# A change to a kernel

A Trainium2 kernel in raw Bass. Each change is traced through the code before it is run; then its result is given, and at the end why.

## The inputs

From the reference program:

~~~python
D_MODEL = 1024
BATCH = 1
SEQ = 256
DEPTH = 2
N_A_LAYERS = DEPTH // 2
N_B_LAYERS = DEPTH - N_A_LAYERS
N_DENSE = (DEPTH + 1) // 2
N_MOE = DEPTH // 2
NORM_EPS = 1e-6
MLSTM_HEADS = 4
MLSTM_DQK = D_MODEL // (2 * MLSTM_HEADS)
MLSTM_DV = D_MODEL // MLSTM_HEADS
MLSTM_CHUNK = 64
MLSTM_PROJ = MLSTM_HEADS * (2 * MLSTM_DQK + 2 * MLSTM_DV + 2)
MLSTM_SPLITS = (MLSTM_HEADS * MLSTM_DQK,
                2 * MLSTM_HEADS * MLSTM_DQK,
                2 * MLSTM_HEADS * MLSTM_DQK + MLSTM_HEADS * MLSTM_DV,
                2 * MLSTM_HEADS * MLSTM_DQK + 2 * MLSTM_HEADS * MLSTM_DV,
                2 * MLSTM_HEADS * MLSTM_DQK + 2 * MLSTM_HEADS * MLSTM_DV + MLSTM_HEADS)
ATT_HEADS = 8
ATT_KV_HEADS = 2
HEAD_DIM = D_MODEL // ATT_HEADS
MOBA_BLOCK = 256
MOBA_TOPK = 3
QUERY_BLOCK = 128
ROPE_THETA = 500000.0
ROT_DIM = HEAD_DIM // 4
D_FF = 2816
N_EXPERTS = 8
TOP_K_EXPERTS = 2
D_EXPERT = 3584
kernel_name = 'yoco_mlstm_moba_moe_block'
def setup_inputs(seed: int = 0) -> dict:
    key = jax.random.key(seed)
    ks = jax.random.split(key, 20)
    f32 = jnp.float32
    def w(k, shape, fan_in):
        return jax.random.normal(k, shape, f32) * (fan_in ** -0.5)
    def g(k, shape):
        return 1.0 + 0.02 * jax.random.normal(k, shape, f32)
    x = jax.random.normal(ks[0], (BATCH, SEQ, D_MODEL), f32)
    b_i = 0.1 * jax.random.normal(ks[3], (N_A_LAYERS, MLSTM_HEADS), f32)
    b_f = jnp.linspace(3.0, 6.0, MLSTM_HEADS, dtype=f32)[None, :] + 0.1 * jax.random.normal(ks[4], (N_A_LAYERS, MLSTM_HEADS), f32)
    return {
        'x': x,
        'mlstm_norm': g(ks[1], (N_A_LAYERS, D_MODEL)),
        'mlstm_w_in': w(ks[2], (N_A_LAYERS, D_MODEL, MLSTM_PROJ), D_MODEL),
        'mlstm_b_if': jnp.stack([b_i, b_f], axis=1),
        'mlstm_out_norm': g(ks[5], (N_A_LAYERS, MLSTM_HEADS * MLSTM_DV)),
        'mlstm_w_out': w(ks[6], (N_A_LAYERS, MLSTM_HEADS * MLSTM_DV, D_MODEL), MLSTM_HEADS * MLSTM_DV),
        'ffn_norm': g(ks[7], (DEPTH, D_MODEL)),
        'dense_w_gu': w(ks[8], (N_DENSE, D_MODEL, 2 * D_FF), D_MODEL),
        'dense_w_down': w(ks[9], (N_DENSE, D_FF, D_MODEL), D_FF),
        'moe_router': w(ks[10], (N_MOE, D_MODEL, N_EXPERTS), D_MODEL),
        'moe_w_gu': w(ks[11], (N_MOE, N_EXPERTS, D_MODEL, 2 * D_EXPERT), D_MODEL),
        'moe_w_down': w(ks[12], (N_MOE, N_EXPERTS, D_EXPERT, D_MODEL), D_EXPERT),
        'kv_norm': g(ks[13], (D_MODEL,)),
        'kv_w': w(ks[14], (D_MODEL, 2 * ATT_KV_HEADS * HEAD_DIM), D_MODEL),
        'moba_norm': g(ks[15], (N_B_LAYERS, D_MODEL)),
        'moba_w_q': w(ks[16], (N_B_LAYERS, D_MODEL, ATT_HEADS * HEAD_DIM), D_MODEL),
        'moba_w_o': w(ks[17], (N_B_LAYERS, ATT_HEADS * HEAD_DIM, D_MODEL), ATT_HEADS * HEAD_DIM),
        'final_norm': g(ks[18], (D_MODEL,)),
    }
def setup_inputs(seed=0):
    import zlib
    import numpy as np
    out = dict(_drawn_inputs(seed))
    spreads = {}
    factors = {'kv_norm': 3.171, 'moba_norm': 3.458, 'final_norm': 2.904}
    for name, (base, spread) in spreads.items():
        noise = np.random.default_rng([zlib.crc32(name.encode()), seed]).standard_normal(out[name].shape)
        drawn = base * np.exp(spread * noise) if base else spread * noise
        out[name] = __import__('jax').numpy.asarray(drawn.astype(out[name].dtype))
    for name, factor in factors.items():
        out[name] = (out[name] * factor).astype(out[name].dtype)
    return out
~~~

## The kernel

This version passes the check below. Parts that the changes do not touch are left out, as marked.

~~~python
from contextlib import ExitStack
import concourse.bass as bass
from concourse import mybir
ALU = mybir.AluOpType
ACT = mybir.ActivationFunctionType
F32 = mybir.dt.float32
F32R = mybir.dt.float32r
I32 = mybir.dt.int32
AX = mybir.AxisListType.X
P = 128
EPS = 1e-6
FAR = 1e30
D = 1024
S = 256
TT = S // P
KT = D // P
MH, MK, MV = 4, 128, 256
# ... lines 18 to 51 left out
PV_BANK = [(0, 7), (1, 2), (3, 4), (5, 6)]
# ... lines 53 to 57 left out
def yoco_block(nc, x_in, mlstm_norm, w_in, b_if, out_norm, w_out, ffn_norm, w_gu, w_down, router,
               e_gu, e_down, kv_norm, kv_w, moba_norm, w_q, w_o, final_norm, rope, out):
    with ExitStack() as ctx:
        def sem(name):
            return ctx.enter_context(nc.semaphore(name))
        def keep(name, shape, dt=F32):
            return ctx.enter_context(nc.sbuf_tensor(name, shape, dt))
        raw = keep("raw", [P, RAW, UNIT])
        wh = keep("wh", [P, SPL, UNIT], F32R)
        wl = keep("wl", [P, SPL, UNIT], F32R)
        x = keep("x", [P, TT, D])
        xr = keep("xr", [P, TT, D])
        xh = keep("xh", [P, KT, S], F32R)
        xl = keep("xl", [P, KT, S], F32R)
        ident = keep("ident", [P, P])
        ones = keep("ones", [P, P])
        onerow = keep("onerow", [MH, S])
        zero = keep("zero", [P, 512], F32R)
        before = keep("before", [P, P])
        late_st = keep("late_st", [P, S])
        late_ts = keep("late_ts", [P, S])
        iota_s = keep("iota_s", [P, SLOTS])
        iota_e = keep("iota_e", [P, TT, NE])
        iota_e8 = keep("iota_e8", [P, TT, NE])
        sel = keep("sel", [MH, MH, P])
        grows = keep("grows", [48, P])
        gains = keep("gains", [P, 48])
        cs = keep("cs", [P, TT, 2, HALF])
        bif = keep("bif", [MH, 2])
        ss = keep("ss", [P, TT])
# ... lines 88 to 93 stand in the diff
        gmoe = keep("gmoe", [P, D])
        phase = ExitStack()
        def sb(name, shape, dt=F32):
            return phase.enter_context(nc.sbuf_tensor(name, shape, dt))
        graw = sb("graw", [P, KT, 2 * MH])
        gh = sb("gh", [P, KT, 2 * MH], F32R)
        gl = sb("gl", [P, KT, 2 * MH], F32R)
        qT = sb("qT", [P, MH, S])
        kT = sb("kT", [P, MH, S])
        v = sb("v", [P, TT, MH, MV + 1])
        sigo = sb("sigo", [P, TT, D])
        gsb = sb("gsb", [P, TT, 2 * MH])
        rows = sb("rows", [MH, 9, S])
        cols = sb("cols", [P, 4, MH])
        enm = sb("enm", [P, TT, MH])
        E = sb("E", [P, MH, 384])
        den = sb("den", [P, TT, MH])
        rden = sb("rden", [P, TT, MH])
# ... lines 112 to 117 stand in the diff
        f_h = sb("f_h", [P, TT, FC])
        f_hth = sb("f_hth", [P, 2, S], F32R)
        f_htl = sb("f_htl", [P, 2, S], F32R)
        phase.close()
        yh2 = sb("yh2", [P, KT, S], F32R)
        yl2 = sb("yl2", [P, KT, S], F32R)
        kvs = sb("kvs", [P, TT, 2 * KVH * HD])
        aqT = sb("aqT", [P, AH, S])
        akT = sb("akT", [P, KVH, S])
        tmp = sb("tmp", [P, 4, TT, AH, HALF])
# ... lines 128 to 135 left out
        xrh = sb("xrh", [P, TT, D], F32R)
        xrl = sb("xrl", [P, TT, D], F32R)
# ... lines 138 to 146 left out
        ywh = sb("ywh", [SLOTS, D], F32R)
        ywl = sb("ywl", [SLOTS, D], F32R)
# ... lines 149 to 171 left out
        ps = [ctx.enter_context(nc.psum_tensor(f"ps{b}", [P, 512], F32)) for b in range(8)]
# ... lines 173 to 176 left out
        x_here = sem("x_here")
        gn_here = sem("gn_here")
# ... lines 179 to 183 left out
        gains_ready = sem("gains_ready")
        nrm_a = sem("nrm_a")
        nrm_d = sem("nrm_d")
        xr0 = sem("xr0")
# ... lines 188 to 196 left out
        v_one = sem("v_one")
# ... lines 198 to 206 left out
        r_done = sem("r_done")
        z_t = sem("z_t")
        z_cols = sem("z_cols")
        e_nm = sem("e_nm")
        m_bc = sem("m_bc")
        d_done = sem("d_done")
        e_done = sem("e_done")
        s_mm = sem("s_mm")
        p_done = sem("p_done")
        pv_done = sem("pv_done")
# ... lines 217 to 222 stand in the diff
        f_mul = sem("f_mul")
        f_t = sem("f_t")
        f_hi = sem("f_hi")
        f_lo = sem("f_lo")
        kv_out = sem("kv_out")
        aq_out = sem("aq_out")
        k_rope = sem("k_rope")
        q_rope = sem("q_rope")
        k_t = sem("k_t")
        q_t = sem("q_t")
# ... lines 233 to 287 left out
        block = ctx.enter_context(nc.Block())
        @block.sync
        def _(sp):
            def load(n, i, dst, src, after=None):
                if after is not None:
                    sp.wait_ge(lo_split, after)
                sp.dma_start(dst, src).then_inc(raw_full[i % RAW], 16)
            def free(n):
                return n - RAW + 1 if n >= RAW else None
            def load_kn(n, w, col, half, step=None):
                src = rows512(w)[:, 4 * half:4 * half + 4, col:col + 512]
                load(n, n, kn(raw, n % RAW), src, free(n))
            for t in range(TT):
                sp.dma_start(x[:, t, :], x_v[:, t, :]).then_inc(x_here, 16)
            sp.wait_ge(gn_here, 16 * 6)
            for j in range(6):
                for half in range(2):
                    load_kn(U_IN + 2 * j + half, w_in[0], 512 * j, half)
            for j in range(2):
                for half in range(2):
                    load_kn(U_OUT + 2 * j + half, w_out[0], 512 * j, half)
            def ffn_gu(i, after, col):
                sp.wait_ge(lo_split, after)
                sp.dma_start(kc(raw, i % RAW), rows512(w_gu[0])[:, :, bass.ds(col, FC)]
                             ).then_inc(raw_full[i % RAW], 16)
            def ffn_down(i, after, row):
                src = w_down[0][bass.ds(row, FC), :].rearrange("(k p) n -> p k n", p=P)
                sp.wait_ge(lo_split, after)
                sp.dma_start(fn(raw, i % RAW), src).then_inc(raw_full[i % RAW], 16)
            ffn_gu(U_FFN, U_FFN - RAW + 1, 0)
            ffn_gu(U_FFN + 1, U_FFN + 1 - RAW + 1, FF)
            with sp.Fori(0, (NFC - 1) // 2) as it:
# ... lines 320 to 333 left out
            def load_expert(e, q, first, last):
                gu = e_gu[0].rearrange("e (k p) n -> e p k n", p=P)
                dn = e_down[0].rearrange("e (k p) n -> e p k n", p=P)
                for i in range(first, last):
# ... lines 338 to 345 left out
                    sp.wait_ge(lo_split, q * UE + (n - RAW + 1))
                    sp.dma_start(dst, src).then_inc(raw_full[n % RAW], 16)
            with sp.Fori(0, NE) as e:
                load_expert(e, e, 0, UE)
            load_expert(0, NE, 0, 2)
            sp.wait_ge(flag_set, 1)
            over = sp.value_load(flag[0:1, 0:1], min_val=0, max_val=S)
            with sp.If(over > SLOTS):
                load_expert(0, NE, 2, UE)
                with sp.Fori(1, NE) as e:
                    load_expert(e, e + NE, 0, UE)
                load_expert(0, 2 * NE, 0, 2)
            for t in range(TT):
                sp.wait_ge(fin, t + 1)
                sp.dma_start(out_v[:, t, :], xr[:, t, :]).then_inc(stored, 16)
            sp.wait_ge(stored, 16 * TT)
# ... lines 362 to 384 left out
            pool.iota(iota_e8[:], pattern=[[0, TT], [1, NE]], base=NE, channel_multiplier=0,
                      allow_small_or_imprecise_dtypes=True).then_inc(pool_ready, 1)
        @block.scalar
        def _(act):
            def split(i, c=0):
                act.wait_ge(raw_full[i % RAW], 16 * c + 16 * (i // RAW + 1))
                if i >= SPL:
                    act.wait_ge(unit_done, RAW * c + (i - SPL + 1))
                act.activation(wh[:, i % SPL, :], raw[:, i % RAW, :], ACT.Copy).then_inc(hi_split, 1)
            def norm_square(i, tile0):
# ... lines 395 to 401 stand in the diff
                act.activation(dst[:, c, :], ps[TURN_BANKS[k][c // 2]][:, c % 2 * S:c % 2 * S + S], ACT.Copy,
                               scale=gains[:, 8 * gain + c:8 * gain + c + 1]).then_inc(x_hi, 1)
            def turn(k, gain, pairs):
                for m in pairs:
                    act.wait_ge(x_turned, 4 * k + m + 1)
                    turn_hi(k, 2 * m, xh, gain)
                    turn_hi(k, 2 * m + 1, xh, gain)
            for k, g in enumerate([mlstm_norm[0], out_norm[0], ffn_norm[0], kv_norm, moba_norm[0],
                                   ffn_norm[1]]):
                act.dma_start(grows[8 * k:8 * k + 8, :], g.rearrange("(k p) -> k p", p=P)).then_inc(gn_here, 16)
            act.dma_start(graw[:], rows512(w_in[0])[:, :, 3072:3080]).then_inc(c_here, 16)
            act.dma_start(bif[:], b_if[0].rearrange("b h -> h b"), allow_slow_non_contiguous=True).then_inc(c_here, 16)
            act.dma_start(cs[:], rope.rearrange("(t p) c h -> p t c h", p=P)).then_inc(c_here, 16)
            act.wait_ge(v_one, 1)
# ... lines 416 to 422 stand in the diff
            split(0)
            split(1)
            act.wait_ge(c_here, 16 * 3)
            act.activation(gh[:], graw[:], ACT.Copy).then_inc(g_hi, 1)
            split(2)
            split(3)
            act.dma_start(rt[:], rows512(router[0])).then_inc(c_late, 16)
            act.dma_start(gmoe[:], ffn_norm[1].partition_broadcast(P)).then_inc(c_late, 16)
            act.dma_start(gfin[:], final_norm.partition_broadcast(P)).then_inc(c_late, 16)
            act.wait_ge(unit_done, 2)
            for h in range(MH):
                act.activation(qT[:, h, :], ps[h][:, 0:S], ACT.Copy).then_inc(q_out, 1)
            split(4)
            split(5)
            split(6)
            split(7)
            act.wait_ge(unit_done, 6)
            act.activation(v[:, 0, 0:2, 0:MV], ps[1][:].rearrange("p (h n) -> p h n", h=2), ACT.Copy).then_inc(va_out, 1)
            act.wait_ge(r_abs, 1)
            act.activation(rows[:, 3, :], rows[:, 2, :], ACT.Exp, scale=-1.0).then_inc(r_ln, 1)
# ... lines 443 to 447 left out
            act.activation(v[:, 0, 2:4, 0:MV], ps[3][:].rearrange("p (h n) -> p h n", h=2), ACT.Copy).then_inc(va_out, 1)
            split(10)
            act.wait_ge(z_cols, 1)
            act.activation(enm[:], cols[:, 2:4, :], ACT.Exp, scale=-1.0).then_inc(e_nm, 1)
            split(11)
            act.wait_ge(unit_done, 10)
            for t in range(TT):
                act.activation(sigo[:, t, 0:512], ps[5 + t][:], ACT.Sigmoid).then_inc(o_out, 1)
            split(12)
            for h in range(MH):
                act.wait_ge(d_done, h + 1)
                act.activation(E[:, h, :], E[:, h, :], ACT.Exp, scale=-1.0).then_inc(e_done, 1)
            split(13)
            act.wait_ge(unit_done, 12)
            for t in range(TT):
                act.activation(sigo[:, t, 512:1024], ps[1 + t][:], ACT.Sigmoid).then_inc(o_out, 1)
            split(14)
            for h in range(MH):
                for t in range(TT):
                    act.wait_ge(rd_done, 2 * h + t + 1)
                    b = PV_BANK[h][t]
                    act.activation(xr[:, t, h * MV:(h + 1) * MV], ps[b][:, 0:MV], ACT.Copy,
                                   scale=rden[:, t, h:h + 1]).then_inc(h_raw, 1)
                    act.activation(junk[:, t, h, :], ps[b][:, 0:MV], ACT.Square, scale=rden[:, t, h:h + 1],
                                   accum_out=hss[:, t, h:h + 1]).then_inc(h_raw, 1)
            act.wait_ge(h_raw, 4 * MH)
            act.activation(hrms[:], hss[:], ACT.Sqrt, scale=1.0 / MV, bias=eps[:, 0:1]).then_inc(h_rms, 1)
            turn(1, 1, range(4))
            split(15)
            split(16)
            turn(2, 2, (0, 1))
            split(17)
            turn(2, 2, (2, 3))
            norm_square(1, (resid, 3))
            norm_root(1)
            split(18)
            def silu_chunk(c, i):
                act.wait_ge(unit_done, RAW * c + (i + 1))
                for t in range(TT):
                    last = act.activation(f_sg[:, t, :], ps[GATE_BANK][:, FC * t:FC * t + FC], ACT.Silu,
                                          scale=rs[:, t:t + 1])
                last.then_inc(f_silu, 1)
# ... lines 490 to 496 stand in the diff
                for jj in range(2):
                    a = U_FFN + 2 + 3 * jj
                    split(a + 2, it)
                    ffn_hi(2 * it + (jj + 1))
                    split(a + 3, it)
                    act.wait_ge(f_mul, 2 * it + (jj + 1))
                    silu_chunk(it, a)
                    split(a + 4, it)
            ffn_hi(NFC)
            split(U_KV + 1)
            turn(3, 3, range(4))
            norm_square(2, (resid, 7))
            norm_root(2)
            split(U_KV + 2)
            for c in range(KT):
# ... lines 512 to 518 stand in the diff
            split(U_KV + 4)
            split(U_KV + 5)
            act.wait_ge(unit_done, U_Q + 2)
            act.activation(xr[:, 0, 0:512], ps[6][:], ACT.Copy, scale=rs[:, 0:1]).then_inc(aq_out, 1)
            split(U_KV + 6)
            act.wait_ge(k_t, 1)
            act.activation(akT[:], ps[4][:].rearrange("p (h s) -> p h s", h=KVH), ACT.Copy).then_inc(kt_out, 1)
            split(U_KV + 7)
            act.wait_ge(unit_done, U_Q + 4)
            act.activation(xr[:, 0, 512:1024], ps[0][:], ACT.Copy, scale=rs[:, 0:1]).then_inc(aq_out, 1)
            split(U_KV + 8)
            for b in (0, 2):
                act.wait_ge(q_t, b + 1)
                act.activation(aqT[:, 2 * b:2 * b + 2, :], ps[b][:].rearrange("p (h s) -> p h s", h=2), ACT.Copy
                               ).then_inc(qt_out, 1)
            for g in range(6):
                act.wait_ge(a_nb, g + 1)
                for h, t, ap in att_heads(g):
                    act.activation(ap, ap, ACT.Exp, bias=nb[:, t, h:h + 1], scale=HD ** -0.5,
                                   accum_out=sm[:, t, h:h + 1])\
                       .then_inc(a_exp, 1)
            for h in range(0, AH, 2):
                act.wait_ge(a_pt, h + 1)
                act.activation(pT[:, h, :], ps[ATT_BANK[h]][:, 0:384], ACT.Copy).then_inc(a_pto, 1)
            for h in range(AH):
                act.wait_ge(a_o, h + 1)
                act.activation(xh[:, h, :], ps[ATT_BANK[h]][:, 0:S], ACT.Copy).then_inc(a_hi, 1)
            split(U_O + 3)
            split(U_O + 4)
            def turn_f32(m):
                act.wait_ge(x_turned, 16 + m + 1)
                for c in (2 * m, 2 * m + 1):
                    act.activation(hnT[:, c, :], ps[TURN_BANKS[4][m]][:, c % 2 * S:c % 2 * S + S], ACT.Copy,
                                   scale=gains[:, 40 + c:40 + c + 1]).then_inc(r_tout, 1)
            turn_f32(0)
            split(U_O + 5)
            norm_square(3, (resid, 11))
            turn_f32(2)
            norm_root(3)
            for t in range(TT):
                act.wait_ge(hn_ready, t + 1)
                act.activation(xrh[:, t, :], xr[:, t, :], ACT.Copy).then_inc(hn_hi, 1)
            act.wait_ge(top_m, 1)
            act.activation(ee[:], dd[:], ACT.Exp).then_inc(top_e, 1)
            def expert_hi(q):
                for b in range(2):
                    act.wait_ge(moe_xg, 2 * q + (b + 1))
                    act.activation(xeh[:, 4 * b:4 * b + 4, :], ps[3 + b][:].rearrange("p (k s) -> p k s", k=4),
                                   ACT.Copy).then_inc(moe_xh, 1)
            expert_hi(0)
            def expert(q):
                c = (UE // RAW) * q
                def hidden_hi(j):
                    act.wait_ge(moe_t, NEC * q + (j + 1))
                    act.activation(hth[:], ps[2][:].rearrange("p (k s) -> p k s", k=4), ACT.Copy).then_inc(moe_hth, 1)
                for i in range(UE):
# ... lines 575 to 582 left out
                    if (kind, j, half) == ("u", 2, 1):
                        act.wait_ge(moe_pt, q + 1)
                        act.activation(phT[:], ps[7][:, 0:S], ACT.Copy).then_inc(moe_ptr, 1)
# ... lines 586 to 588 left out
                    split(U_MOE + i + 2, c)
                act.wait_ge(unit_done, UE * q + (U_MOE + UE))
                act.wait_ge(moe_w, q + 1)
                for b in range(2):
                    act.activation(ywh[:, 512 * b:512 * b + 512], ps[5 + b][:], ACT.Copy, scale=wcol[:, 0:1]
                                   ).then_inc(moe_yh, 1)
            with act.Fori(0, NE) as e:
                expert(e)
            act.wait_ge(flag_set, 1)
            over = act.value_load(flag[0:1, 0:1], min_val=0, max_val=S)
# ... lines 599 to 605 stand in the diff
            links = [0]
            def link(ins):
                links[0] += 1
                ins.then_inc(chain, 1)
                dve.wait_ge(chain, links[0])
            def split(i, c=0):
                dve.wait_ge(hi_split, RAW * c + (i + 1))
                dve.tensor_tensor(wl[:, i % SPL, :], raw[:, i % RAW, :], f32(wh[:, i % SPL, :]), ALU.subtract
                                  ).then_inc(lo_split, 1)
            def norm_sum(i, tile1=None):
                if tile1 is not None:
                    dve.wait_ge(*tile1)
# ... lines 618 to 626 stand in the diff
                                         in1=f32(hi[:, c, :]), op0=ALU.mult, op1=ALU.subtract).then_inc(x_lo, 1)
            def turn(k, gain, pairs):
                for m in pairs:
                    dve.wait_ge(x_hi, 8 * k + 2 * m + 2)
                    turn_lo(k, 2 * m, xh, xl, gain)
                    turn_lo(k, 2 * m + 1, xh, xl, gain)
            def add(t, n, bank):
                dve.tensor_tensor(x[:, t, 512 * n:512 * n + 512], x[:, t, 512 * n:512 * n + 512], ps[bank][:],
                                  ALU.add).then_inc(resid, 1)
            dve.memset(eps[:], EPS).then_inc(v_one, 1)
            dve.memset(f32(zero[:]), 0.0).then_inc(v_one, 1)
            dve.memset(v[:, :, :, MV:MV + 1], 1.0).then_inc(v_one, 1)
            norm_sum(0, (x_here, 16 * TT))
            norm_rs(0)
            dve.tensor_scalar(xr[:, 1, :], x[:, 1, :], rs[:, 1:2], None, ALU.mult).then_inc(xr1, 1)
            dve.wait_ge(gains_t, 1)
            dve.tensor_copy(gains[:], ps[0][:, 0:48]).then_inc(gains_ready, 1)
            dve.wait_ge(gains_ready, 1)
            turn(0, 0, range(4))
            split(0)
            split(1)
            split(2)
            split(3)
            dve.wait_ge(g_hi, 1)
            dve.tensor_tensor(gl[:], graw[:], f32(gh[:]), ALU.subtract).then_inc(g_lo, 1)
            split(4)
            dve.wait_ge(unit_done, 4)
            for h in range(MH):
                dve.tensor_copy(kT[:, h, :], ps[4 + h][:, 0:S]).then_inc(k_out, 1)
            split(5)
            dve.wait_ge(g_mm, 1)
            dve.tensor_copy(gsb[:], ps[0][:, 0:16].rearrange("p (t g) -> p t g", t=TT)).then_inc(g_sb, 1)
            split(6)
            dve.wait_ge(unit_done, 6)
            dve.tensor_copy(v[:, 1, 0:2, 0:MV], ps[2][:].rearrange("p (h n) -> p h n", h=2)).then_inc(vd_out, 1)
            dve.wait_ge(g_rows, 1)
            dve.tensor_scalar(rows[:, 0, :], ps[0][0:MH, 0:S], bif[:, 0:1], None, ALU.add).then_inc(r_done, 1)
            link(dve.tensor_scalar(rows[:, 1, :], ps[0][0:MH, S:2 * S], bif[:, 1:2], None, ALU.add))
            dve.scalar_tensor_tensor(out=rows[:, 2, :], in0=rows[:, 1, :], scalar=-1.0, in1=rows[:, 1, :],
                                     op0=ALU.mult, op1=ALU.max).then_inc(r_abs, 1)
            split(7)
            dve.wait_ge(r_ln, 2)
            link(dve.scalar_tensor_tensor(out=rows[:, 5, :], in0=rows[:, 1, :], scalar=0.0, in1=rows[:, 4, :],
                                          op0=ALU.min, op1=ALU.subtract))
            dve.wait_ge(pool_ready, POOL_ALL)
            link(dve.tensor_tensor_scan(rows[:, 6, :], onerow[:], rows[:, 5, :], 0.0, ALU.mult, ALU.add))
            dve.wait_ge(r_done, 1)
            link(dve.tensor_tensor(rows[:, 7, :], rows[:, 0, :], rows[:, 6, :], ALU.subtract))
            link(dve.tensor_tensor_scan(rows[:, 8, :], rows[:, 7, :], rows[:, 7, :], 0.0, ALU.max, ALU.max))
            dve.tensor_tensor(rows[:, 0, :], rows[:, 6, :], rows[:, 8, :], ALU.add).then_inc(r_done, 1)
            split(8)
            dve.wait_ge(unit_done, 8)
            dve.tensor_copy(v[:, 1, 2:4, 0:MV], ps[4][:].rearrange("p (h n) -> p h n", h=2)).then_inc(vd_out, 1)
# ... lines 680 to 690 left out
                dve.scalar_tensor_tensor(out=E[:, h, S:S + P], in0=mb[:, P:S], scalar=cols[:, 1, h:h + 1],
                                         in1=late_st[:, 0:P], op0=ALU.subtract, op1=ALU.max).then_inc(d_done, 1)
            split(12)
            split(13)
            for h in range(MH):
                dve.wait_ge(s_mm, h + 1)
                dve.wait_ge(e_done, h + 1)
                dve.scalar_tensor_tensor(out=E[:, h, :], in0=ps[3 + h][:, 0:384], scalar=MK ** -0.5, in1=E[:, h, :],
                                         op0=ALU.mult, op1=ALU.mult).then_inc(p_done, 1)
            dve.wait_ge(e_nm, 1)
            for h in range(MH):
                for t in range(TT):
                    dve.wait_ge(pv_done, 2 * h + t + 1)
                    nq, d = ps[PV_BANK[h][t]][:, MV:MV + 1], den[:, t, h:h + 1]
# ... lines 705 to 712 stand in the diff
                    xs = xr[:, t, h * MV:(h + 1) * MV]
                    dve.scalar_tensor_tensor(out=xs, in0=xs, scalar=hrs[:, t, h:h + 1],
                                             in1=sigo[:, t, h * MV:(h + 1) * MV], op0=ALU.mult, op1=ALU.mult
                                             ).then_inc(h_norm, 1)
            turn(1, 1, range(4))
            split(14)
            split(15)
            dve.wait_ge(unit_done, 14)
            for t in range(TT):
                add(t, 0, 4 + t)
            split(16)
            turn(2, 2, (0, 1))
            split(17)
            dve.wait_ge(unit_done, 16)
            for t in range(TT):
                add(t, 1, 6 + t)
            norm_sum(1, (resid, 4))
            turn(2, 2, (2, 3))
# ... lines 731 to 733 left out
            def ffn_mul(j, up):
                dve.wait_ge(f_silu, j)
                dve.wait_ge(unit_done, up)
                for t in range(TT):
                    last = dve.scalar_tensor_tensor(out=f_h[:, t, :], in0=ps[UP_BANK][:, FC * t:FC * t + FC],
                                                    scalar=rs[:, t:t + 1], in1=f_sg[:, t, :], op0=ALU.mult,
                                                    op1=ALU.mult)
# ... lines 741 to 757 left out
            for t in range(TT):
                add(t, 0, Y_BANK[t][0])
            dve.wait_ge(unit_done, U_KV)
            for t in range(TT):
                add(t, 1, Y_BANK[t][1])
            norm_sum(2, (resid, 8))
            turn(3, 3, range(4))
# ... lines 765 to 771 left out
            def rope_rotate(full, n_heads):
                a, b = full[:, :, :, 0:HALF], full[:, :, :, HALF:ROT]
                for g in range(TT):
# ... lines 775 to 777 left out
                    dve.tensor_tensor(w[0], a[:, g], cos, ALU.mult)
                    dve.tensor_tensor(w[1], b[:, g], sin, ALU.mult)
                    dve.tensor_tensor(w[2], b[:, g], cos, ALU.mult)
                    link(dve.tensor_tensor(w[3], a[:, g], sin, ALU.mult))
                    dve.tensor_tensor(a[:, g], w[0], w[1], ALU.subtract)
                    last = dve.tensor_tensor(b[:, g], w[2], w[3], ALU.add)
                    if g == 0:
                        link(last)
# ... lines 786 to 790 left out
            dve.tensor_scalar(xr[:, 1, 0:512], ps[7][:], rs[:, 1:2], None, ALU.mult).then_inc(aq_out, 1)
# ... lines 792 to 794 left out
            dve.tensor_scalar(xr[:, 1, 512:1024], ps[1][:], rs[:, 1:2], None, ALU.mult).then_inc(aq_out, 1)
            dve.wait_ge(aq_out, 4)
            rope_rotate(xr[:].rearrange("p t (h d) -> p t h d", h=AH), AH).then_inc(q_rope, 1)
# ... lines 798 to 802 left out
            for g in range(6):
# ... lines 804 to 807 left out
                link(dve.tensor_tensor(scg, ps[ATT_SBANK[g]][:].rearrange("p (h s) -> p h s", h=heads), mask, ALU.add))
                link(dve.tensor_reduce(mx[:, t, h0:h0 + heads], scg, AX, ALU.max))
                dve.tensor_scalar(nb[:, t, h0:h0 + heads], mx[:, t, h0:h0 + heads], -HD ** -0.5, None, ALU.mult
                                  ).then_inc(a_nb, 1)
            count = 0
            for g in range(6):
# ... lines 814 to 816 left out
                link(dve.reciprocal(rsm[:, t, h0:h0 + heads], sm[:, t, h0:h0 + heads]))
                scg = sc[:, g, :].rearrange("p (h s) -> p h s", h=heads)
                dve.tensor_tensor(scg, scg, rsm[:, t, h0:h0 + heads].unsqueeze(2).to_broadcast([P, heads, n]), ALU.mult
# ... lines 820 to 828 left out
            for t in range(TT):
                add(t, 0, 2 + t)
            split(U_O + 4)
            def turn_f32(m):
                dve.wait_ge(x_turned, 16 + m + 1)
                for c in (2 * m, 2 * m + 1):
                    dve.tensor_scalar(hnT[:, c, :], ps[TURN_BANKS[4][m]][:, c % 2 * S:c % 2 * S + S],
                                      gains[:, 40 + c:40 + c + 1], None, ALU.mult).then_inc(r_tout, 1)
# ... lines 837 to 839 left out
            for t in range(TT):
                add(t, 1, 4 + t)
# ... lines 842 to 845 left out
            for t in range(TT):
                dve.scalar_tensor_tensor(out=xr[:, t, :], in0=x[:, t, :], scalar=rs[:, t:t + 1], in1=gmoe[:],
                                         op0=ALU.mult, op1=ALU.mult).then_inc(hn_ready, 1)
            dve.wait_ge(r_mm, 1)
            for t in range(TT):
                last = dve.tensor_scalar(lg[:, t, :], ps[2][:, NE * t:NE * t + NE], rs[:, t:t + 1], None, ALU.mult)
            link(last)
            def wide(col):
                return col[:].unsqueeze(2).to_broadcast([P, TT, NE])
            def first_max(src, m, i, oh):
                link(dve.tensor_reduce(m[:], src[:], AX, ALU.max))
                link(dve.tensor_tensor(eq[:], src[:], wide(m), ALU.is_equal))
                link(dve.scalar_tensor_tensor(out=cand[:], in0=eq[:], scalar=-float(NE), in1=iota_e8[:],
                                              op0=ALU.mult, op1=ALU.add))
                link(dve.tensor_reduce(i[:], cand[:], AX, ALU.min))
                link(dve.tensor_tensor(oh[:], iota_e[:], wide(i), ALU.is_equal))
            first_max(lg, m1, i1, oh1)
            link(dve.scalar_tensor_tensor(out=l2[:], in0=oh1[:], scalar=-3e38, in1=lg[:], op0=ALU.mult, op1=ALU.add))
            first_max(l2, m2, i2, oh2)
            dve.tensor_tensor(msk[:], oh1[:], oh2[:], ALU.add).then_inc(top_d, 1)
            dve.tensor_tensor(dd[:], m2[:], m1[:], ALU.subtract).then_inc(top_m, 1)
            dve.wait_ge(hn_hi, TT)
            dve.tensor_tensor(xrl[:], xr[:], f32(xrh[:]), ALU.subtract).then_inc(hn_lo, 1)
            dve.wait_ge(rk_mm, 1)
            dve.wait_ge(top_d, 1)
            link(dve.scalar_tensor_tensor(out=eq[:], in0=ps[5][:, 0:2 * NE].rearrange("p (t e) -> p t e", t=TT),
                                          scalar=1.0, in1=msk[:], op0=ALU.add, op1=ALU.mult))
            link(dve.tensor_scalar(rank[:, 0:NE, :], eq[:].rearrange("p t e -> p e t"), -1.0, None, ALU.add))
            dve.tensor_scalar(rank[:, NE, :], rank[:, 0, :], -float(SLOTS), None, ALU.add)
            link(dve.tensor_reduce(most[:], ps[5][:, 2 * NE:3 * NE], AX, ALU.max))
# ... lines 876 to 887 left out
            link(dve.tensor_scalar(w2[:], ee[:], 1.0, None, ALU.add))
            link(dve.reciprocal(w1[:], w2[:]))
            link(dve.tensor_tensor(w2[:], ee[:], w1[:], ALU.mult))
            dve.tensor_tensor(cmb[:], oh1[:], wide(w1), ALU.mult)
            link(dve.tensor_tensor(cmb2[:], oh2[:], wide(w2), ALU.mult))
            link(dve.tensor_tensor(cmb[:], cmb[:], cmb2[:], ALU.add))
            cmb_et = cmb[:].rearrange("p t e -> p e t")
            link(dve.tensor_copy(cw[:, :, :, 0], cmb_et))
# ... lines 896 to 902 left out
            def expert(q, e):
# ... lines 904 to 908 left out
                for i in range(UE):
# ... lines 910 to 912 left out
                    if (kind, half) == ("u", 1):
                        dve.wait_ge(unit_done, UE * q + (U_MOE + i))
                        dve.wait_ge(moe_silu, NEC * q + (j + 1))
                        dve.tensor_tensor(hh[:], sg[:], ps[1][:], ALU.mult).then_inc(moe_h, 1)
                    if (kind, j, half) == ("d", 1, 1):
                        dve.wait_ge(moe_ptr, q + 1)
                        dve.tensor_reduce(wcol[:], ps[7][:, S:S + 2], AX, ALU.add).then_inc(moe_w, 1)
# ... lines 920 to 926 left out
                for b in range(2):
                    dve.wait_ge(moe_yh, 2 * q + (b + 1))
                    dve.scalar_tensor_tensor(out=ywl[:, 512 * b:512 * b + 512], in0=ps[5 + b][:],
                                             scalar=wcol[:, 0:1], in1=f32(ywh[:, 512 * b:512 * b + 512]),
                                             op0=ALU.mult, op1=ALU.subtract).then_inc(moe_yl, 1)
                dve.wait_ge(moe_bank, 4 * q + 4)
                for k in range(4):
                    t, n = k // 2, k % 2
                    dve.wait_ge(moe_sc, 4 * q + (k + 1))
                    xs = x[:, t, 512 * n:512 * n + 512]
                    dve.tensor_tensor(xs, xs, ps[SC_BANK[k]][:], ALU.add).then_inc(moe_bank, 1)
# ... lines 938 to 942 left out
            with dve.If(over > SLOTS):
                dve.tensor_scalar(rank[:], rank[:], -float(SLOTS), None, ALU.add).then_inc(flag_set, 1)
# ... lines 945 to 950 left out
            for t in range(TT):
                dve.scalar_tensor_tensor(out=xr[:, t, :], in0=x[:, t, :], scalar=rs[:, t:t + 1], in1=gfin[:],
                                         op0=ALU.mult, op1=ALU.mult).then_inc(fin, 1)
        @block.tensor
        def _(pe):
# ... lines 956 to 968 left out
            def turn(k, m, src):
                bank = ps[TURN_BANKS[k][m]]
                for c in (2 * m, 2 * m + 1):
                    for t in range(TT):
                        last = pe.transpose(bank[:, c % 2 * S + t * P:c % 2 * S + (t + 1) * P],
                                            src[:, t, c * P:(c + 1) * P], ident[:])
                last.then_inc(x_turned, 1)
            pe.wait_ge(pool_ready, POOL_ALL)
            pe.wait_ge(gn_here, 16 * 6)
            pe.transpose(ps[0][:, 0:48], grows[:], ident[0:48, 0:48]).then_inc(gains_t, 1)
            pe.wait_ge(xr0, 1)
            pe.wait_ge(xr1, 1)
            for m in range(4):
                turn(0, m, xr)
            pe.wait_ge(gains_ready, 1)
# ... lines 984 to 1013 left out
            for a, (row, t) in enumerate([(7, 0), (7, 1), (0, 0), (0, 1)]):
# ... lines 1015 to 1034 left out
                pe.matmul(ps[3 + h][:, S:S + P], kT[:, h, P:S], qT[:, h, P:S], start=True, stop=True
                          ).then_inc(s_mm, 1)
            pe.wait_ge(v_one, 3)
            for h in range(MH):
                pe.wait_ge(p_done, MH if h >= 2 else h + 1)
                if h == 0:
                    pe.wait_ge(d_done, MH)
                if h == 1:
                    pe.wait_ge(o_out, 4)
                pe.matmul(ps[PV_BANK[h][0]][:, 0:MV + 1], E[:, h, 0:P], v[:, 0, h, :], start=True, stop=True
                          ).then_inc(pv_done, 1)
                b = ps[PV_BANK[h][1]][:, 0:MV + 1]
                pe.matmul(b, E[:, h, P:S], v[:, 0, h, :], start=True, stop=False)
                pe.matmul(b, E[:, h, S:S + P], v[:, 1, h, :], start=False, stop=True).then_inc(pv_done, 1)
            pe.wait_ge(h_norm, 8)
            for m in range(4):
                turn(1, m, xr)
            for n in range(2):
                for half in range(2):
                    pe.wait_ge(x_lo, 8 + 4 * half + 4 if n == 0 else 16)
                    if (n, half) == (1, 1):
                        pe.wait_ge(resid, 2)
                        turn(2, 0, x)
                        turn(2, 1, x)
                    project(U_OUT + 2 * n + half, half, (4 + 2 * n, 5 + 2 * n), xh, xl)
            pe.wait_ge(resid, 4)
            turn(2, 2, x)
            turn(2, 3, x)
            def gate_up(i, bank, c=0, turned=None):
                pe.wait_ge(lo_split, RAW * c + (i + 1))
                for t in range(TT):
                    for f in range(KT):
                        if turned is not None and t == 0:
# ... lines 1068 to 1108 left out
            turn(3, 0, x)
            turn(3, 1, x)
            pe.wait_ge(resid, 8)
            turn(3, 2, x)
            turn(3, 3, x)
# ... lines 1114 to 1128 left out
            for h in range(AH):
                for t in range(TT):
                    last = pe.transpose(ps[h // 2][:, (h % 2) * S + t * P:(h % 2) * S + (t + 1) * P],
                                        xr[:, t, h * HD:(h + 1) * HD], ident[:])
# ... lines 1133 to 1157 left out
            for n in range(2):
                for half in range(2):
                    pe.wait_ge(a_lo, 4 * half + 4 if n == 0 else AH)
                    if (n, half) == (1, 1):
                        pe.wait_ge(resid, 10)
                        turn(4, 0, x)
                        turn(4, 1, x)
                    project(U_O + 2 * n + half, half, (2 + 2 * n, 3 + 2 * n), xh, xl)
            pe.wait_ge(resid, 12)
            turn(4, 2, x)
            turn(4, 3, x)
# ... lines 1169 to 1182 left out
            def gather():
                for b in range(2):
                    for kk in range(4):
                        f = 4 * b + kk
                        for t in range(TT):
                            for k, src in enumerate((xrh, xrl)):
# ... lines 1189 to 1254 left out
_INS = ['x', 'mlstm_norm', 'mlstm_w_in', 'mlstm_b_if', 'mlstm_out_norm', 'mlstm_w_out', 'ffn_norm', 'dense_w_gu',
        'dense_w_down', 'moe_router', 'moe_w_gu', 'moe_w_down', 'kv_norm', 'kv_w', 'moba_norm', 'moba_w_q',
# ... lines 1257 to 1262 left out
def kernel(**inputs):
# ... lines 1264 to 1273 left out
    args.append(nc.dram_tensor("out_0_dram", (1, S, D), F32, kind="ExternalOutput").ap())
# ... lines 1275 to 1277 left out
~~~

## The check

Each version is built for the chip and then run in the instruction-level simulator with its race detector on. The run must end, and the outputs must be finite and agree with the reference within bounds. A version can fail by a data race, a semaphore race, a deadlock, NaN or inf, wrong values, a read of memory that it has not written, or a refusal by the build. The simulator fills memory that was never written with NaN and refuses most reads of bytes that still belong to an earlier tile.

## Change 1, to the kernel above

~~~diff
--- before.py
+++ after.py
@@ -88,6 +88,9 @@
         eps = keep("eps", [P, 1])
         warm = keep("warm", [P, 1])
         rms = keep("rms", [P, TT])
+        var = keep("var", [P, TT])
+        r0 = keep("r0", [P, TT])
+        t1 = keep("t1", [P, TT])
         rs = keep("rs", [P, TT])
         rt = keep("rt", [P, KT, NE])
         gfin = keep("gfin", [P, D])
@@ -112,6 +115,9 @@
         hss = sb("hss", [P, TT, MH])
         hrms = sb("hrms", [P, TT, MH])
         hrs = sb("hrs", [P, TT, MH])
+        hvar = sb("hvar", [P, TT, MH])
+        hr0 = sb("hr0", [P, TT, MH])
+        ht1 = sb("ht1", [P, TT, MH])
         junk = sb("junk", [P, TT, MH, MV])
         phase.close()
         f_sg = sb("f_sg", [P, TT, FC])
@@ -217,6 +223,7 @@
         rd_done = sem("rd_done")
         h_raw = sem("h_raw")
         h_rms = sem("h_rms")
+        h_rs = sem("h_rs")
         h_norm = sem("h_norm")
         y_half = sem("y_half")
         f_silu = sem("f_silu")
@@ -395,7 +402,7 @@
                 act.wait_ge(*tile0)
                 act.activation(xr[:, 0, :], x[:, 0, :], ACT.Square, accum_out=ss[:, 0:1]).then_inc(nrm_a, 1)
             def norm_root(i):
-                act.wait_ge(nrm_d, 2 * i + 1)
+                act.wait_ge(nrm_d, 6 * i + 1)
                 act.wait_ge(nrm_a, 2 * i + 1)
                 act.activation(rms[:], ss[:], ACT.Sqrt, scale=1.0 / D, bias=eps[:, 0:1]).then_inc(nrm_a, 1)
             def turn_hi(k, c, dst, gain):
@@ -416,7 +423,7 @@
             act.activation(warm[:], eps[:], ACT.Sqrt)
             norm_square(0, (x_here, 16 * TT))
             norm_root(0)
-            act.wait_ge(nrm_d, 2)
+            act.wait_ge(nrm_d, 6)
             act.activation(xr[:, 0, :], x[:, 0, :], ACT.Copy, scale=rs[:, 0:1]).then_inc(xr0, 1)
             act.wait_ge(gains_ready, 1)
             turn(0, 0, range(4))
@@ -490,7 +497,7 @@
             def ffn_hi(j):
                 act.wait_ge(f_t, j)
                 act.activation(f_hth[:], ps[HT_BANK][:].rearrange("p (k s) -> p k s", k=2), ACT.Copy).then_inc(f_hi, 1)
-            act.wait_ge(nrm_d, 4)
+            act.wait_ge(nrm_d, 12)
             silu_chunk(0, U_FFN)
             split(19)
             with act.Fori(0, (NFC - 1) // 2) as it:
@@ -512,7 +519,7 @@
                 act.wait_ge(x_lo, 24 + c // 2 * 2 + 2)
                 turn_hi(3, c, yh2, 4)
             split(U_KV + 3)
-            act.wait_ge(nrm_d, 6)
+            act.wait_ge(nrm_d, 18)
             act.wait_ge(unit_done, U_Q)
             for t in range(TT):
                 act.activation(kvs[:, t, :], ps[2 + t][:], ACT.Copy, scale=rs[:, t:t + 1]).then_inc(kv_out, 1)
@@ -599,7 +606,7 @@
             with act.If(over > SLOTS):
                 with act.Fori(0, NE) as e:
                     expert(e + NE)
-            norm_square(4, (nrm_d, 9))
+            norm_square(4, (nrm_d, 25))
             norm_root(4)
         @block.vector
         def _(dve):
@@ -618,9 +625,21 @@
                 dve.tensor_tensor_reduce(xr[:, 1, :], x[:, 1, :], x[:, 1, :], 1.0, 0.0, ALU.mult, ALU.add,
                                          ss[:, 1:2]).then_inc(nrm_d, 1)
             def norm_rs(i):
+                dve.wait_ge(nrm_a, 2 * i + 1)
+                dve.tensor_scalar(var[:], ss[:], 1.0 / D, EPS, ALU.mult, ALU.add).then_inc(nrm_d, 1)
                 dve.wait_ge(nrm_a, 2 * i + 2)
-                dve.reciprocal(rs[:], rms[:]).then_inc(nrm_d, 1)
-                dve.wait_ge(nrm_d, 2 * i + 2)
+                newton(rs, rms, r0, t1, var, nrm_d, 6 * i + 2)
+                dve.wait_ge(nrm_d, 6 * i + 6)
+            def newton(r, root, first, t, w, done, n):
+                dve.reciprocal(first[:], root[:]).then_inc(done, 1)
+                dve.wait_ge(done, n + 1)
+                dve.scalar_tensor_tensor(out=t[:], in0=first[:], scalar=-0.5, in1=first[:], op0=ALU.mult,
+                                         op1=ALU.mult).then_inc(done, 1)
+                dve.wait_ge(done, n + 2)
+                dve.tensor_tensor(t[:], t[:], w[:], ALU.mult).then_inc(done, 1)
+                dve.wait_ge(done, n + 3)
+                dve.scalar_tensor_tensor(out=r[:], in0=t[:], scalar=1.5, in1=first[:], op0=ALU.add,
+                                         op1=ALU.mult).then_inc(done, 1)
             def turn_lo(k, c, hi, lo, gain):
                 dve.scalar_tensor_tensor(out=lo[:, c, :], in0=ps[TURN_BANKS[k][c // 2]][:, c % 2 * S:c % 2 * S + S],
                                          scalar=gains[:, 8 * gain + c:8 * gain + c + 1],
@@ -705,8 +724,11 @@
                     link(dve.tensor_scalar(d, nq, -1.0, enm[:, t, h:h + 1], ALU.mult, ALU.max))
                     link(dve.tensor_scalar(d, nq, d, None, ALU.max))
                     dve.reciprocal(rden[:, t, h:h + 1], den[:, t, h:h + 1]).then_inc(rd_done, 1)
+            dve.wait_ge(h_raw, 4 * MH)
+            dve.tensor_scalar(hvar[:], hss[:], 1.0 / MV, EPS, ALU.mult, ALU.add).then_inc(h_rs, 1)
             dve.wait_ge(h_rms, 1)
-            link(dve.reciprocal(hrs[:], hrms[:]))
+            newton(hrs, hrms, hr0, ht1, hvar, h_rs, 1)
+            dve.wait_ge(h_rs, 5)
             dve.wait_ge(o_out, 4)
             for t in range(TT):
                 for h in range(MH):
~~~

### Trace

1. The hunks in order.
 - Hunk 1 adds `var`, `r0`, `t1`, each `[P, TT]` F32, 8 bytes a partition.
 - Hunk 2 adds `hvar`, `hr0`, `ht1`, each `[P, TT, MH]`, 32 bytes a partition, in the first phase before `junk`.
 - Hunk 3 adds the semaphore `h_rs`.
 - Hunk 4 changes the wait in `norm_root` from `2 * i + 1` to `6 * i + 1` on `nrm_d`.
 - Hunks 5 to 8 change ACT's `nrm_d` waits: 2 to 6, 4 to 12, 6 to 18, 9 to 25.
 - Hunk 9 rewrites `norm_rs`, with a new read of `ss` into `var`, and adds `newton`.
 - Hunk 10 replaces the linked reciprocal of `hrms` by `hvar` plus `newton` on `h_rs`.

2. Space and aliasing. The new persistent tensors hold 24 bytes a partition, the new phase tensors 96 bytes. The full total cannot be formed from the printed allocations, and the growth is small. The phase buffers are overlaid after `phase.close()`, the first overlay users being `f_sg`, `f_h` and their neighbours. The first `f_sg` write is in `silu_chunk(0, U_FFN)`, behind `nrm_d >= 12`. DVE reaches that count only after `norm_rs(1)`, long after its wait on `h_rs >= 5`. The last use of `hvar`, `hr0` and `ht1` is therefore complete.

3. Counts on `nrm_d`. One norm gives 1 from `norm_sum`, 1 from `var`, and 4 from `newton`, six in all.
 - For i = 0: sum 1, var 2, reciprocal 3, square term 4, product 5, result 6. With n = 2 the waits are 3, 4, 5, then 6.
 - For i = 2: sum 13, var 14, newton 15 to 18. With n = 14 the waits are 15, 16, 17, 18.
 - For i = 4: sum 25, var 26, newton 27 to 30.
 ACT's `norm_root` waits 1, 7, 13, 19, 25, each the sum's increment. The waits 6, 12 and 18 are results of norms 0, 1 and 2, and 25 is the sum of norm 4. The old values 2, 4, 6 and 9 map one to one. All increments shown come from DVE, so no count is met by a different engine's increment.

4. Does the chain inside `newton` compute the right thing? `first` = 1/root, `t` = -0.5·first², `t` = t·w, `r` = (t + 1.5)·first. With w = mean square + EPS this is the Newton step for 1/sqrt(w). `var` is `ss / D + EPS`, the same argument that ACT gives to Sqrt with `bias=eps`. `hvar` uses `1.0 / MV`, like `hrms`. The values agree with the reference when operands are current. `newton` is defined after `norm_rs`, but the first call `norm_rs(0)` is later, so the name resolves.

5. Operands. All are SBUF, F32, on 128 partitions starting at partition 0, and the scalars are immediates. Two-input instructions start in one quadrant. The in-place `t` product reads and writes the same elements, with the previous writer waited at `n + 2`. `r0`, `t1` and `var` are reused by the next norm, but DVE has waited through `6 * i + 6` by then, so those reads have finished.

6. The head norm. ACT writes `hss` by `accum_out=hss[:, t, h:h + 1]`, and each (h, t) gives two `h_raw` increments, 16 in all. DVE now has `dve.wait_ge(h_raw, 4 * MH)`, which is 16, so `hvar` reads finished columns. Then `h_rs` goes to 1 with `hvar`. `newton(..., h_rs, 1)` waits 2, 3 and 4, and the outer wait is 5. The product that reads `hvar` stands behind `h_rs >= 3`, which covers the first increment. `hrms` is behind `h_rms >= 1`. The `hrs` readers are behind `h_rs >= 5`. This part is ordered.

7. The new read of `ss`. Who writes its two columns? ACT writes column 0: `accum_out=ss[:, 0:1]).then_inc(nrm_a, 1)`, value `2 * i + 1`. DVE writes column 1: `dve.tensor_tensor_reduce(xr[:, 1, :], ... ss[:, 1:2]).then_inc(nrm_d, 1)`, value `6 * i + 1`. The new line `dve.tensor_scalar(var[:], ss[:], ...)` reads both, and its only new wait is `dve.wait_ge(nrm_a, 2 * i + 1)`.
 Does that wait cover column 1? For i = 0, `norm_sum(0, (x_here, 16 * TT))` and `norm_rs(0)` are adjacent on DVE. ACT's `norm_square(0, (x_here, 16 * TT))` depends on the load of x and earlier ACT work. No DVE `nrm_d` increment stands before it. So `nrm_a` can be 1 while the reduce on DVE is still in flight. Nothing waits for `nrm_d >= 1` on DVE before the read.

8. Was it ordered before the change? The old reciprocal read `rms`, behind `nrm_a >= 2 * i + 2`, which ACT raises in `norm_root` after `act.wait_ge(nrm_d, 2 * i + 1)`. The only reader of column 1 was ACT, behind DVE's own increment. In the new code `nrm_a >= 2 * i + 2` comes after the `var` instruction, so it no longer helps this read.

9. Can DVE's queue order close it? The Trainium skill's VectorE page says the DRAIN does not make a same-engine read-after-write safe: a `[P,1]` statistic from a reduction was read stale by the next op without a semaphore. That measurement used it as a scalar operand. Here it is a tensor element of a two-element read, a still shorter distance behind the write. The kernel itself puts `link` or a semaphore between such pairs, for instance around `tensor_reduce` into `mx` and the next reader. A wait on a different engine's unrelated count gives no edge.

10. Other norms. For i = 1, `turn(2, 2, (2, 3))` stands after `norm_sum(1, ...)`, and its `x_hi` waits concern ACT's turned tiles, not the sum. The call of `norm_rs(1)` is in omitted lines, so its exact neighbours are not settled. The i = 0 case is fully printed and suffices.

11. Weighing. The counts, formula, head norm and aliasing close. The one open access is `ss[:, 1:2]`, written by `tensor_tensor_reduce` and read by `var` with no ordering edge, on every schedule, at the first norm. A race detector meets it before any value is compared. If the engine's in-order handling happened to be accepted, the version would pass. The forecast is a data race on `ss` in `norm_rs(0)`.

Verdict before the run: it fails with a data race (chance of passing: 5 in 100).

### Result

The version failed with a data race.

~~~text
RaceCondition: Single-core race (core 0)
READ(ss) without proper synchronization with prior op WRITE(ss) which is DVE instruction #4, but this READ is only synchronized with DVE instructions through #1.
Prior Instruction I-2064 : DVE TENSOR_TENSOR_REDUCE wait:S[x_here]>=32 out=[dt.float32@xr_set+1024:[[2048, 128], [1, 1024]], dt.float32@ss_set+1:[[2, 128], [1, 1]]] in=[dt.float32@x_set+1024:[[2048, 128], [1, 1024]], dt.float32@x_set+1024:[[2048, 128], [1, 1024]], 0, 1] isa_opcode=174 verify=True op_name=TENSOR_TENSOR_REDUCE rd1_en=True subdim=0 shape=CustomDveShape.TTSS imm2=0.0 row=1 perf_max=0 stateful=False 
Current Instruction I-2066 : DVE TensorScalarPtr wait:S[nrm_a]>=1 out=[dt.float32@var_set:[[2, 128], [1, 2]]] in=[dt.float32@ss_set:[[2, 128], [1, 2]], 0.0009765625, 0.000001] op0=AluOpType.mult reverse0=False op1=AluOpType.add reverse1=False apply_transpose=False is_tensor_scalar_addr=False is_scalar_tensor_tensor=False is_tensor_tensor_scan=False negate_second_output=False  update:S[nrm_d]++1
~~~

## Trying a fix

Step 7 found this fault. Prior I-2064 is its `tensor_tensor_reduce` writing `ss[:, 1:2]` (`ss_set+1`, DVE #4); current I-2066 is its `var` instruction with `nrm_a>=1`, synchronized through DVE #1. `norm_rs` needs the sum's count, `nrm_d >= 6 * i + 1`, covering every norm.

~~~diff
--- before.py
+++ after.py
@@ -626,4 +626,5 @@
                                          ss[:, 1:2]).then_inc(nrm_d, 1)
             def norm_rs(i):
+                dve.wait_ge(nrm_d, 6 * i + 1)
                 dve.wait_ge(nrm_a, 2 * i + 1)
                 dve.tensor_scalar(var[:], ss[:], 1.0 / D, EPS, ALU.mult, ALU.add).then_inc(nrm_d, 1)
~~~

The new wait completes column 1 before `var` reads it, while `nrm_a` covers column 0. `var`'s increment comes after the one ACT's `norm_root` counts, so that wait cannot race. The sum precedes each call and raises exactly `6 * i + 1`, so no deadlock follows. Space is unchanged. Calls for later norms lie in left-out lines, and the head norm's waits already look complete, so only a hidden second fault remains a risk. Chance of passing: 93 in 100.

The patched version passed the check.

The run confirms that waiting for `nrm_d >= 6 * i + 1` before `var` clears the race and deadlocks nowhere in the check; the patched version was not run on a chip. The patch orders the read of `ss` at every call, because it sits inside `norm_rs`, and keeps the whole change; whether the calls for norms 1 to 3 lacked an edge before it depends on left-out lines. The wait on the sum's own count is not the only cure: `nrm_a >= 2 * i + 2` placed before `var` would order the read too, since ACT raises that count after its wait for the sum. The head norm needed no mending.

## Why change 1 failed

The message gives the rule: a read must be synchronized with the write before it, even on the same engine. Before the change DVE never read `ss`; ACT did, behind `nrm_d`, and DVE read `rms` behind `nrm_a >= 2 * i + 2`. A chip can be harmed: the Trainium skill's VectorE page reports stale reads of a reduced statistic by the next op, which took it as its per-partition scalar operand. Whether this pair goes stale there is not run.

The trace in hindsight. The forecast was right. Steps 7 and 8 decided it. Step 9 has one false phrase, "a still shorter distance behind the write": the measured case is already the next consecutive op. Its conclusion stands. Step 3's counts recompute, but it rules out only a different engine's increment. The increment of `var` comes after that of the reduce, which `norm_root` counts, with or without the added wait: both come from DVE compute instructions. The failure settles step 11's doubt whether in-order handling would be accepted: it is not. Step 10 left `norm_rs(1)` open, since its neighbours are left out; the patched version passed with all norms.

To carry over. When a change adds a read of a buffer, check that every write to the bytes read is ordered before it, the reading engine's earlier write included: for instance by a wait on that writer's own increment, or on a count that is raised only after such a wait.
